# A change to a kernel

A Trainium2 kernel in raw Bass. Each change is traced through the code before it is run; then its result is given, and at the end why.

## The inputs

From the reference program:

~~~python
D_MODEL = 1024
BATCH = 1
SEQ = 512
DEPTH = 1
ROPE_THETA = 500000.0
EPS = 1e-6
Q_BLOCK = 128
NEG = -1e30
MLA_HEADS = 8
MLA_NOPE = 64
MLA_ROPE = 32
MLA_QK = MLA_NOPE + MLA_ROPE
MLA_V = 64
MLA_Q_LORA = 768
MLA_KV_LORA = 256
NSA_HEADS = 8
NSA_KV_GROUPS = 2
NSA_REP = NSA_HEADS // NSA_KV_GROUPS
NSA_HEAD = 64
NSA_ROT = NSA_HEAD // 4
CMP_LEN = 32
CMP_STRIDE = 16
CMP_HIDDEN = 256
SEL_LEN = 64
SEL_TOP = 8
SEL_Q_BLOCK = 64
WINDOW = 256
N_NSA_BRANCH = 3
FORCE_BONUS = 1e4
KV_W = NSA_KV_GROUPS * NSA_HEAD
N_BRANCH = 2
D_FF = -(-8 * D_MODEL // (3 * 256)) * 256
N_MOD = 6
IN_SIZES = (MLA_Q_LORA, MLA_KV_LORA, MLA_ROPE, NSA_HEADS * NSA_HEAD,
            KV_W, KV_W, KV_W, KV_W, KV_W, KV_W,
            NSA_HEADS * N_NSA_BRANCH, D_MODEL, D_MODEL)
D_IN = sum(IN_SIZES)
DEPTH_2 = 2
HEAD_DIM = 64
N_HEADS = D_MODEL // HEAD_DIM
N_HEADS_A = N_HEADS // 4
N_HEADS_B = N_HEADS // 4
N_HEADS_C = N_HEADS - N_HEADS_A - N_HEADS_B
WIDTH_A = N_HEADS_A * HEAD_DIM
def setup_inputs(seed=0):
    out = dict(first_inputs(seed))
    for name, value in second_inputs(seed + 1).items():
        if name != "x":
            out[name + "_2"] = value
    return out
def setup_inputs(seed=0):
    import zlib
    import numpy as np
    out = dict(_drawn_inputs(seed))
    spreads = {}
    factors = {'norm1_gain': 8.0,
     'mla_q_a_gain': 8.0,
     'mla_kv_a_gain': 8.0,
     'mla_q_gain': 8.0,
     'mla_k_gain': 8.0,
     'nsa_q_gain': 8.0,
     'nsa_kc_gain': 8.0,
     'nsa_ks_gain': 8.0,
     'nsa_kw_gain': 8.0,
     'cmp_pos_k': 8.0,
     'cmp_w1_k': 3.048,
     'cmp_w2_k': 3.172,
     'cmp_pos_v': 4.097,
     'norm2_gain': 7.092,
     'g_mix_2': 2.992,
     'lambda_k1_2': 4.108,
     'lambda_q2_2': 2.84,
     'g_diff_2': 42.848,
     'g_ffn_2': 7.945,
     'conv_b_2': 15.498,
     'g_final_2': 22.924}
    for name, (base, spread) in spreads.items():
        noise = np.random.default_rng([zlib.crc32(name.encode()), seed]).standard_normal(out[name].shape)
        drawn = base * np.exp(spread * noise) if base else spread * noise
        out[name] = __import__('jax').numpy.asarray(drawn.astype(out[name].dtype))
    for name, factor in factors.items():
        out[name] = (out[name] * factor).astype(out[name].dtype)
    return out
~~~

## The kernel

This version passes the check below. Parts that the changes do not touch are left out, as marked.

~~~python
import math
from contextlib import ExitStack
import numpy as np
import concourse.bass as bass
from concourse import mybir
D_MODEL, SEQ = 1024, 512
P = 128
KD = D_MODEL // P
TT = SEQ // P
LAYERS = 2
MLA_HEADS, MLA_NOPE, MLA_ROPE, MLA_V = 8, 64, 32, 64
MLA_QK = MLA_NOPE + MLA_ROPE
# ... lines 13 to 21 left out
D_FF = 2816
FB = D_FF // P
SLAB, PIECE = 2048, 512
# ... lines 25 to 33 left out
N_UP, N_DOWN, N_IN2 = D_FF // 128, FB // 2, 12
# ... lines 35 to 55 left out
        self.slot = [j % RING for j in range(total - 4)] + [4, 5, 6, 7]
        self.before, held = [], {}
        for j, slot in enumerate(self.slot):
            self.before.append(held.get(slot))
            held[slot] = j
        self.after = {before: j for j, before in enumerate(self.before) if before is not None}
# ... lines 62 to 72 left out
PAIRS, PLAIN, IN_HALVED = 8, 6, 4
# ... lines 74 to 87 left out
        self.first = (PLAIN + PAIRS) * layer
        self.split_parts = FB * (1 + layer)
        self.whole_hi = self.up + PLAIN - HALVED - 1 - layer - 10 * (1 + layer)
        self.parts = KD * 4 + 4 + (KD + 4) * layer
        self.slot = self.up % 2
# ... lines 93 to 105 left out
COUNTS = [PairCounts(layer) for layer in range(LAYERS)]
IN_ORDER = ("M1", "M2", "M4", "M5", "M6", "M3", "M7")
FORM = {"M4": 3, "M5": 2, "M6": 0, "M7": 1}
class InputCounts:
    def __init__(self, layer):
        self.layer = layer
        self.base = COUNTS[layer].up - N_IN2 - N_WOUT
        self.slot = self.base % 2
# ... lines 114 to 156 left out
def build(nc, xT_d, slabs_d, ada_d, c_d, cols_d, rows_d, consts_d, strips_d, pos_d, cpos_d,
# ... lines 158 to 162 left out
    with ctx:
# ... lines 164 to 167 left out
        xT = sb("xT", [P, KD, SEQ])
        raw = sb("raw", [P, 2, SLAB])
        w_hi = sb("w_hi", [P, 2, SLAB], f32r)
        w_lo = sb("w_lo", [P, 2, SLAB], f32r)
# ... lines 172 to 181 left out
        small = sb("small", [P, 64])
# ... lines 183 to 256 left out
        t3 = at("t3", 49152, [P, KD + 1, SEQ])
# ... lines 258 to 266 left out
        b_hi = at("b_hi", 77824, [P, FB, SEQ], f32r)
        b_lo = at("b_lo", 32768, [P, FB, SEQ], f32r)
# ... lines 269 to 277 left out
        t4 = at("t4", 81920, [P, KD + 1, SEQ])
# ... lines 279 to 287 left out
        ys_hi = [at(f"ys_hi{i}", 81920 + 8192 * i, [P, 4, 256], f32r) for i in range(4)]
        ys_lo = [at(f"ys_lo{i}", 86016 + 8192 * i, [P, 4, 256], f32r) for i in range(4)]
# ... lines 290 to 299 left out
        PS = ctx.enter_context(nc.psum_tensor("PS", [P, 8, 512], f32))
# ... lines 301 to 312 left out
        def col(name, i=0, n=1):
            a = COLS[name][0]
            return cols[:, a + i:a + i + n]
# ... lines 316 to 318 left out
        ident, mean_w = const("ident"), const("mean")
# ... lines 320 to 322 left out
        eps_c = small[:, 0:1]
# ... lines 324 to 333 left out
        hi_done, slab_split, slab_used = sem("hi_done"), sem("slab_split"), sem("slab_used")
# ... lines 335 to 338 left out
        x_ready, sq_ready, mean_ready, root_ready = sem("x_ready"), sem("sq_ready"), sem("mean_ready"), sem("root_ready")
        pair_ready, squares_folded = sem("pair_ready"), sem("squares_folded")
        part_ready, part_hi, part_low = sem("part_ready"), sem("part_hi"), sem("part_low")
        banks_drained, bank_done, bank_free = sem("banks_drained"), sem("bank_done"), sem("bank_free")
# ... lines 343 to 384 left out
        gates_silu, pair_done, b_hi_ready, b_low_ready = (sem("gates_silu"), sem("pair_done"), sem("b_hi_ready"),
                                                          sem("b_low_ready"))
        in_formed, xt_sum, xt_pool, xt_hi = sem("in_formed"), sem("xt_sum"), sem("xt_pool"), sem("xt_hi")
# ... lines 388 to 449 left out
        def _(sp):
# ... lines 451 to 484 left out
            def some_ada(o, part, home, first=None, ks=range(KD)):
                for k in ks:
                    if o + k >= 2:
                        sp.wait_ge(ada_used, o + k - 1)
                    if first and k < 2:
                        sp.wait_ge(*first)
# ... lines 491 to 518 left out
            first = KD * (4 + LAYERS) + 4 + 4 * LAYERS
            for k in range(0, KD, 2):
                sp.wait_ge(part_ready, first + k + 2)
                sp.dma_start(out_d[:, k:k + 2, :], t3[:, k:k + 2, :]).then_inc(stored, 16)
            sp.wait_ge(stored, 16 * KD // 2)
        @block.gpsimd
        def _(pool):
# ... lines 526 to 531 left out
            def split(slot, n, nth, first=False, piece=SLAB, size=SLAB):
                pool.wait_ge(slab_loaded[slot], 16 * nth + 16)
                if not first:
                    pool.wait_ge(slab_used, n - 1)
# ... lines 536 to 551 left out
            def layer_low(layer, ct):
                b11, b12, b21, b22 = (t3[:, k:k + 4, q:q + 256] for k in (0, 4) for q in (0, 256))
                x1, x2, x3, x4 = x_sums
# ... lines 555 to 561 left out
                pool.wait_ge(part_ready, ct.parts + KD)
                nc.gpsimd.tensor_tensor(x1[:], b12, b11, ALU.subtract).then_inc(part_ready, 1)
                pool.drain()
                nc.gpsimd.tensor_tensor(x2[:], b22, x1[:], ALU.subtract).then_inc(part_ready, 1)
                whole_low(ct.up + 4)
                nc.gpsimd.tensor_tensor(x3[:], b22, b12, ALU.subtract).then_inc(part_ready, 1)
                pool.drain()
                nc.gpsimd.tensor_tensor(x4[:], b21, x2[:], ALU.subtract).then_inc(part_ready, 1)
                whole_low(ct.up + 5)
                for n in range(PAIRS):
# ... lines 572 to 575 left out
                    nc.gpsimd.tensor_tensor(w_lo[:, v, 0:1024], raw[:, v, 0:1024], w_hi[:, v, 0:1024].bitcast(f32),
                                            ALU.subtract)
                    low(n, "M7").then_inc(op_pool_low, 1)
# ... lines 579 to 585 left out
                for a, b in ((0, 512), (512, 1024), (1024, 1536), (1536, 2048)):
                    pool.wait_ge(op_hi, ct.highs + 7 * PAIRS + (1 if b < 2048 else 2))
                    last = nc.gpsimd.tensor_tensor(w_lo[:, g, a:b], raw[:, g, a:b], w_hi[:, g, a:b].bitcast(f32),
# ... lines 589 to 593 left out
            def input_low(ct):
                def low(n, what):
                    pool.wait_ge(op_hi, ct.high(n, what))
                    return nc.gpsimd.tensor_tensor(in_ring(w_lo, ct, n, what), in_operand(ct, what),
                                                   in_ring(w_hi, ct, n, what).bitcast(f32), ALU.subtract)
                x3 = in_sums[FORM["M7"]]
                pool.wait_ge(in_formed, KD * (ct.layer + 1))
                nc.gpsimd.tensor_tensor(x3[:], in_form[:, 4:8, 256:512], in_form[:, 0:4, 256:512], ALU.subtract
                                        ).then_inc(xt_pool, 1)
                def release(n):
                    pool.wait_ge(w_summed, ct.sums + 4 * n + 4)
                    pool.drain().then_inc(slab_split, 1)
                for n in range(IN_HALVED):
                    low(n, "M1").then_inc(op_pool_low, 1)
# ... lines 608 to 621 stand in the diff
                    for half in (0, 1):
                        c = slice(1024 * half, 1024 * half + 1024)
                        pool.wait_ge(op_hi, ct.highs + 7 * IN_HALVED + 2 * s + half + 1)
                        last = nc.gpsimd.tensor_tensor(w_lo[:, slot, c], raw[:, slot, c], w_hi[:, slot, c].bitcast(f32),
# ... lines 626 to 629 left out
            def halved_low():
                for j, (what, n) in enumerate(PRODUCTS.order):
                    name = OPERAND[what]
                    if name in ("S1", "S4"):
                        continue
# ... lines 635 to 637 left out
                    nc.gpsimd.tensor_tensor(ring_slot(w_lo, j), operand(j), ring_slot(w_hi, j).bitcast(f32), ALU.subtract
                                            ).then_inc(slab_split if name == "A22" else op_pool_low, 1)
                own.skipped += HALVED + 1
            def split_first(n):
                pool.wait_ge(slab_loaded[n], 16)
                cuts = [slice(a, a + PIECE) for a in range(0, SLAB, PIECE)]
                def low(j):
                    pool.wait_ge(piece_hi, 4 * n + j + 1)
                    nc.gpsimd.tensor_tensor(w_lo[:, n, cuts[j]], raw[:, n, cuts[j]], w_hi[:, n, cuts[j]].bitcast(f32),
                                            ALU.subtract).then_inc(piece_split, 1)
                for j in range(4):
                    nc.gpsimd.tensor_tensor(w_hi[:, n, cuts[j]], raw[:, n, cuts[j]], zero[:, 0:PIECE], ALU.add
# ... lines 650 to 722 left out
            for n in [mlp0] + [mlp0 + N_UP + N_DOWN + layer * PER_LAYER + first for layer in range(LAYERS)
                               for first in (0, N_IN2 + N_WOUT)]:
# ... lines 725 to 728 left out
                for layer, ct in enumerate(COUNTS):
# ... lines 730 to 733 left out
                if n == mlp0:
# ... lines 735 to 739 left out
                    for u in (0, 1):
                        cut = slice(512 * u, 512 * u + 512)
                        if u:
                            pool.wait_ge(op_dve_low, PRODUCTS.dve_low[-1] + 1)
                        low = nc.gpsimd.tensor_tensor(w_lo[:, 0, cut], raw[:, 0, cut], w_hi[:, 0, cut].bitcast(f32),
                                                      ALU.subtract)
# ... lines 746 to 751 stand in the diff
                self.tile = self.value = self.map = self.pair = self.acopies = self.dcopies = 0
                self.turn = self.turn_a = self.turn_d = self.part = self.ffn = self.conv = 0
                self.x = self.free = self.pairs = self.roots = self.mixes = self.folds = 0
        def meeting(name, eng, at_):
# ... lines 756 to 762 left out
        def slab_view(t, slot, k, n):
            return t[:, slot, 0:k * n].rearrange("p (k n) -> p k n", k=k)
# ... lines 765 to 880 left out
        def whole(n, src, w, dst, scale):
# ... lines 882 to 923 left out
        def _(pe):
# ... lines 925 to 930 left out
            def norm(t, residual=True, warm=16):
                ks = (3, 5, 6, 7) if residual else range(KD)
                for k in ks:
                    if residual and k < 6:
                        pe.wait_ge(pair_ready, at_.pairs + 1)
                        at_.pairs += 1
                    else:
                        pe.wait_ge(sq_ready, KD * at_.norms + k + 1)
                    last = nc.tensor.matmul(PS[:, 0, :], mean_w, t[:, k, :], start=not residual and k == 0,
                                            stop=k == ks[-1])
                last.then_inc(mean_ready, 1)
                at_.norms += 1
                for _ in range(warm):
                    nc.tensor.matmul(PS[:, 7 if residual else 3, 0:256], ident, causal[:, 0:256], start=True, stop=True)
            def mean_of_first(t):
                def after(b):
                    if b == KD - 2:
                        pe.wait_ge(pair_ready, at_.pairs + 1)
                        at_.pairs += 1
                        nc.tensor.matmul(PS[:, 0, :], mean_w, t[:, 1, :], start=True, stop=False)
                return after
# ... lines 952 to 955 left out
            def slab_tokens(slot, hi, lo, k0, nk, n, banks, halves, start, stop, ready=None,
                            banks_ready=None, between=None):
                wh, wl = slab_view(w_hi, slot, nk, n), slab_view(w_lo, slot, nk, n)
# ... lines 959 to 986 left out
            def input_halves(ct, t, inside):
# ... lines 988 to 997 left out
                def mean(k):
                    if k == 3:
                        squares_mean(t, 4)
                def product(n, what):
# ... lines 1002 to 1026 left out
                    bank, first = in_bank(n, what), what in ("M1", "M2", "M4", "M5")
                    wh, wl = in_ring(w_hi, ct, n, what), in_ring(w_lo, ct, n, what)
                    for i in (0, 1):
                        out = PS[:, bank, 256 * i:256 * i + 256]
                        for k in range(4):
                            ts = slice(128 * i, 128 * i + 128)
                            if what in FORM:
                                xh, xl = ys_hi[FORM[what]][:, k, ts], ys_lo[FORM[what]][:, k, ts]
                            else:
                                k0, q0 = {"M1": (0, 0), "M2": (4, 0), "M3": (4, 256)}[what]
                                ts = slice(q0 + 128 * i, q0 + 128 * i + 128)
                                xh, xl = f_hi[:, k0 + k, ts], f_lo[:, k0 + k, ts]
                            nc.tensor.matmul(out, xh, wh[:, k, :], start=first and i == k == 0, stop=False,
                                             skip_group_check=True)
# ... lines 1041 to 1057 left out
            def slab_features(slot, nk, n, hi_k, lo_k, bank_of, start, stop, ready=None, bank_ready=None,
                              order=None, banks_signal=False, after=None, first_signal=None):
                wh, wl = slab_view(w_hi, slot, nk, n), slab_view(w_lo, slot, nk, n)
                steps = ([(k, b) for b in order for k in range(nk)] if order
                         else [(k, b) for k in range(nk) for b in range(n // 128)])
                for k, b in steps:
# ... lines 1064 to 1067 left out
                    bs = slice(128 * b, 128 * b + 128)
# ... lines 1069 to 1077 left out
            def project(hi, lo, n, ready, bank_ready=None, after=None, by_bank=1, first=0):
                for s in range(first, n):
                    pe.wait_ge(slab_split, at_.slab + 1)
                    slab_features(at_.slab % 2, 2, 1024, lambda k: hi[:, 2 * s + k, :], lambda k: lo[:, 2 * s + k, :],
# ... lines 1082 to 1084 left out
                                  after=after if s == n - 1 else None)
                    at_.slab += 1
            def project_halves(t):
                base, par = at_.slab, at_.slab % 2
# ... lines 1089 to 1095 left out
                for s in range(N_DOWN):
# ... lines 1097 to 1099 left out
                    slab_features((par + s) % 2, 2, 1024, lambda k: b_hi[:, 2 * s + k, :], lambda k: b_lo[:, 2 * s + k, :],
# ... lines 1101 to 1104 left out
                                  banks_signal=s == N_DOWN - 1)
# ... lines 1106 to 1112 left out
            def up_halves():
# ... lines 1114 to 1119 left out
                for j, (what, n) in enumerate(PRODUCTS.order):
# ... lines 1121 to 1127 left out
                    if n == 0 and what in ("M5", "M6", "M7", "M4"):
                        pe.wait_ge(part_low, at_.part + {"M5": 1, "M6": 3, "M7": 2, "M4": 4}[what])
# ... lines 1130 to 1144 left out
                    if what in ("M6", "M3", "M7"):
                        pe.wait_ge(snapped, 3 * n + {"M6": 1, "M3": 2, "M7": 3}[what])
                    out = PS[:, 4 + n % 2 if what == "M2" else 2 + n % 2 if what in ("M5", "M3") else n % 2, 0:256]
                    wh, wl = ring_slot(w_hi, j), ring_slot(w_lo, j)
                    for k in range(4):
                        xh, xl = moving_half(what, k)
                        first = what in ("M1", "M5", "M2") and k == 0
# ... lines 1152 to 1154 left out
                    last.then_inc(slab_used if what == "M4" else op_used, 1)
# ... lines 1156 to 1162 left out
            def gates():
                ready, par = part_waits(), at_.slab % 2
# ... lines 1165 to 1173 left out
            def early_pair(base, layer):
                def bank_free_of(b):
                    pe.wait_ge(x_ready, at_.x + b + 1)
# ... lines 1177 to 1181 left out
            def up_pairs(layer):
                ct = COUNTS[layer]
                base, par = at_.slab, at_.slab % 2
# ... lines 1185 to 1193 left out
                def product(n, what):
# ... lines 1195 to 1201 left out
                    if n == 0 and what in ("M5", "M6", "M7", "M4"):
                        pe.wait_ge(part_low, x_at + {"M5": 1, "M6": 2, "M7": 3, "M4": 4}[what])
# ... lines 1204 to 1212 left out
                    if what in ("M6", "M3", "M7"):
                        pe.wait_ge(snapped, ct.snaps + 3 * n + {"M6": 1, "M3": 2, "M7": 3}[what])
                    out = PS[:, 5 if what == "M2" else 6 if what in ("M5", "M3") else 4, 0:256]
                    wh, wl = pair_ring(w_hi, ct, n, what), pair_ring(w_lo, ct, n, what)
                    for k in range(4):
                        xh, xl = moving_half(what, k)
                        first = what in ("M1", "M5", "M2") and k == 0
                        nc.tensor.matmul(out, wh[:, k, :], xh, start=first, stop=False, skip_group_check=True)
                        nc.tensor.matmul(out, wh[:, k, :], xl, start=False, stop=False, skip_group_check=True)
                        last = nc.tensor.matmul(out, wl[:, k, :], xh, start=False, stop=k == 3, skip_group_check=True)
                    last.then_inc(slab_used if what == "M4" else op_used, 1)
                def value(n, b):
                    wh, wl = slab_view(w_hi, 1 - ct.slot, 8, 256), slab_view(w_lo, 1 - ct.slot, 8, 256)
                    bs = slice(128 * b, 128 * b + 128)
# ... lines 1227 to 1231 left out
                    for k in range(KD):
                        last = three(PS[:, b, :], wh[:, k, bs], wl[:, k, bs], f_hi[:, k, :], f_lo[:, k, :],
                                     k == 0, k == KD - 1)
                    last.then_inc(slab_used if b else up_first, 1)
                for n in range(PAIRS):
                    for what in SEVEN[:6]:
                        product(n, what)
                    value(n, 0)
                    product(n, "M4")
# ... lines 1241 to 1246 stand in the diff
                def bank_ready(b):
                    if b < 2:
                        pe.wait_ge(conv_ready, ct.feats + FB - 1 + b)
                    elif b == 2:
# ... lines 1251 to 1256 left out
                        pe.wait_ge(c11_taken, ct.taken + PAIRS)
                    else:
                        pe.wait_ge(c12_taken, ct.taken + PAIRS)
                for n in range(N_DOWN):
# ... lines 1261 to 1273 stand in the diff
                for n, it in enumerate(items):
                    src, w = it[0], (P if split else it[1])
                    if ready:
                        ready(n)
# ... lines 1278 to 1498 left out
            wh, wl = slab_view(w_hi, at_.slab % 2, 2, 1024), slab_view(w_lo, at_.slab % 2, 2, 1024)
            for tt in range(TT):
# ... lines 1501 to 1512 left out
                last.then_inc(kv_done if tt < TT - 1 else slab_used, 1)
# ... lines 1514 to 1549 left out
            project(m_hi, m_lo, N_WOUT, part_waits(),
                    lambda b: pe.wait_ge(bank_free, at_.free + 8 + b + 1), mean_of_first(t3), by_bank=2)
# ... lines 1552 to 1562 left out
            for layer in range(LAYERS):
# ... lines 1564 to 1627 left out
                pe.wait_ge(slab_split, at_.slab + 1)
                slab_features(at_.slab % 2, 2, 1024, lambda k: o_hi[:, k, :], lambda k: o_lo[:, k, :],
                              lambda b: b, True, False, ready=lambda k: pe.wait_ge(turned_dve, base + order.index(k) + 1),
                              bank_ready=o2_banks, order=(0, 1, 2, 4, 5, 6, 7, 3), after=last_turn)
                at_.slab += 1
# ... lines 1633 to 1639 stand in the diff
            at_ = Place()
            meet = meeting("act", act, at_)
            A = nc.scalar.activation
            def norm(t, hi, shift=None, residual=True):
                A(small[:, 8:9], eps_c, ACT.Sqrt)
                for k in range(KD):
                    if residual:
                        act.wait_ge(x_ready, at_.x + k + 1)
                    A(PS[:, k, :] if residual and k in (0, 2, 4) else t[:, k, :], xT[:, k, :], ACT.Square
                      ).then_inc(sq_ready, 1)
                if residual:
                    at_.x += KD
                at_.norms += 1
                act.wait_ge(mean_ready, at_.norms)
                at_.roots += 1
                A(t[:, KD, :] if residual else PS[:, 1, :], PS[:, 0, :], ACT.Sqrt, bias=eps_c).then_inc(root_ready, 1)
                if hi is not None:
                    high_parts(t, hi, shift)
            def high_parts(t, hi, shift=None):
                for k in range(KD):
                    act.wait_ge(part_ready, at_.part + k + 1)
                    if shift is None:
                        A(hi[:, k, :], t[:, k, :], ACT.Copy).then_inc(part_hi, 1)
                    else:
                        A(hi[:, k, :], t[:, k, :], ACT.Identity, bias=shift[:, k:k + 1]).then_inc(part_hi, 1)
                at_.part += KD
            def gained(t, hi, gain):
                A(small[:, 8:9], eps_c, ACT.Sqrt)
                for k in range(KD):
                    act.wait_ge(x_ready, at_.x + k + 1)
                    A(PS[:, 5, :] if k == 5 else t[:, k, :], xT[:, k, :], ACT.Square).then_inc(sq_ready, 1)
                    A(hi[:, k, :], xT[:, k, :], ACT.Copy, scale=gain[:, k:k + 1]).then_inc(gain_hi, 1)
                for k in range(KD):
                    A(in_form[:, k, :], xT[:, k, :], ACT.Copy, scale=gain[:, k:k + 1]).then_inc(in_formed, 1)
                at_.x += KD
                at_.norms += 1
                at_.mixes += 1
            def input_halves(ct):
                layer = ct.layer
                def form_high(what, ready, n):
                    act.wait_ge(ready, n)
                    A(ys_hi[FORM[what]][:], in_sums[FORM[what]][:], ACT.Copy).then_inc(xt_hi, 1)
                def high(n, what):
# ... lines 1683 to 1688 left out
                    A(in_ring(w_hi, ct, n, what), in_operand(ct, what), ACT.Copy).then_inc(op_hi, 1)
                def last_high(s, half):
                    m, c = ct.base + N_IN2 - 2 + s, slice(1024 * half, 1024 * half + 1024)
                    act.wait_ge(slab_loaded[m % 2], 16 * (m // 2) + 16)
                    A(w_hi[:, m % 2, c], raw[:, m % 2, c], ACT.Copy).then_inc(op_hi, 1)
# ... lines 1694 to 1698 left out
                act.wait_ge(slab_used, ct.base + 1)
# ... lines 1700 to 1704 left out
                A(tok, tok, ACT.Sqrt, bias=eps_c).then_inc(root_ready, 1)
# ... lines 1706 to 1708 left out
                act.wait_ge(slab_used, ct.base + 2)
# ... lines 1710 to 1714 left out
                for n in range(IN_HALVED):
                    final = n == IN_HALVED - 1
# ... lines 1717 to 1721 left out
                    act.wait_ge(slab_used, ct.slab(n, 0) + 1)
# ... lines 1723 to 1741 left out
                    act.wait_ge(slab_used, ct.slab(n, 1) + 1)
# ... lines 1743 to 1761 left out
            def attend(jobs, ring, also=None, late=None):
# ... lines 1763 to 1765 left out
                for step in range(plan.steps):
                    if step < n:
# ... lines 1768 to 1772 left out
                        A(probs_slot(ring, plan.slots[step], 128 * nb),
                          masked_slot(ring, plan.masks[step], 128 * nb), ACT.Exp,
                          scale=-1.0,
                          bias=negmax[:, step % 8:step % 8 + 1],
# ... lines 1777 to 1800 left out
            def first_mod(k):
                act.wait_ge(mod_summed, k + 1)
                A(mod[:, KD + k:KD + k + 1], mod[:, KD + k:KD + k + 1], ACT.Identity, scale=col("norm1", k),
                  bias=norm1_b[:, k:k + 1])
# ... lines 1805 to 2067 left out
            def mlp(layer):
# ... lines 2069 to 2096 left out
                def high(n, what):
                    j = SEVEN.index(what)
                    if n == 0 and j < 4:
                        act.wait_ge(slab_used, ct.up + PLAIN - 1)
                    elif what == "M2":
                        act.wait_ge(slab_used, ct.gate_slab(n - 1) + 1)
# ... lines 2103 to 2109 left out
                    A(pair_ring(w_hi, ct, n, what), pair_operand(ct, n, what), ACT.Copy).then_inc(op_hi, 1)
# ... lines 2111 to 2113 left out
                def b_high(f):
                    act.wait_ge(prod_ready, ct.feats + f + 1)
                    A(b_hi[:, f, :], a_all[:, f, :], ACT.Copy).then_inc(b_hi_ready, 1)
                def sum_high(i):
                    act.wait_ge(part_ready, at_.part + i + 1)
# ... lines 2119 to 2139 left out
                for n in range(PAIRS):
                    to = g_all[:, n % 2]
                    final = n == PAIRS - 1
                    act.wait_ge(slab_loaded[v], 16 * (ct.value_slab(n) // 2) + 16)
                    act.wait_ge(slab_used, ct.value_slab(n) - 1)
                    for a in (0, 1024):
                        A(w_hi[:, v, a:a + 1024], raw[:, v, a:a + 1024], ACT.Copy).then_inc(hi_done, 1)
# ... lines 2147 to 2159 left out
                    if final:
                        act.wait_ge(slab_loaded[g], 16 * ((ct.up + N_UP) // 2) + 16)
                        act.wait_ge(op_used, ct.used(n, "M7"))
                        A(w_hi[:, g, 0:1536], raw[:, g, 0:1536], ACT.Copy).then_inc(op_hi, 1)
# ... lines 2164 to 2169 left out
                    act.wait_ge(slab_used, ct.gate_slab(n) + 1)
                    A(to[:, 1, 0:256], PS[:, 4, 0:256], ACT.Copy).then_inc(c21_taken, 1)
                    if final:
                        A(w_hi[:, g, 1536:2048], raw[:, g, 1536:2048], ACT.Copy).then_inc(op_hi, 1)
# ... lines 2174 to 2179 left out
                for f in range(2, FB):
                    if f >= 4 and f % 2 == 0:
                        act.wait_ge(slab_used, ct.up + N_UP + f // 2 - 1)
# ... lines 2183 to 2186 left out
            for layer in range(LAYERS):
                gained(t4, f_hi, col("mix", layer * KD, KD))
                input_halves(INPUTS[layer])
                act.wait_ge(lam_summed, layer + 1)
                A(small[:, 4:6], small[:, 4:6], ACT.Exp).then_inc(lam_ready, 1)
# ... lines 2192 to 2202 left out
                act.wait_ge(slab_used, at_.slab)
# ... lines 2204 to 2211 left out
                def o2_also(step):
                    if step == DIFF_SQ:
                        act.wait_ge(out_used, m0 + 8)
                        A(sq_2[:], O2[:, :, 768:1024], ACT.Square).then_inc(diff_sq, 1)
                    if step == DIFF_ROOT:
                        act.wait_ge(diff_sum, layer + 1)
                        A(stats[:, 0:16], stats[:, 0:16], ACT.Sqrt, scale=1.0 / HD, bias=eps_c).then_inc(diff_root, 1)
# ... lines 2219 to 2222 left out
                        n = o2_step[step - 1]
                        o2_high(n, O2_TURNS[n][1])
                attend(two_jobs, (ring_2, ring_x, ring_y), also=o2_also, late=single_turns)
                o2_high(KD - 1, 3)
# ... lines 2227 to 2233 stand in the diff
            at_ = Place()
            meet = meeting("dve", dve, at_)
            V = nc.vector
            def then(_ins):
                dve.drain()
# ... lines 2239 to 2247 left out
            def norm(t, hi, lo, scale, shift=None, kept=None):
                at_.norms += 1
                at_.roots += 1
                dve.wait_ge(root_ready, at_.roots)
                inv = t[:, KD, :] if kept is None else kept[:]
                then(V.reciprocal(inv, t[:, KD, :]))
                scaled(t, hi, lo, inv, scale, shift)
            def scaled(t, hi, lo, inv, scale, shift=None):
                for k in range(KD + 1):
                    if k < KD:
                        V.scalar_tensor_tensor(out=t[:, k, :], in0=xT[:, k, :], scalar=scale[:, k:k + 1],
                                               in1=inv, op0=ALU.mult, op1=ALU.mult
                                               ).then_inc(part_ready, 1)
# ... lines 2261 to 2263 left out
            def banks(use):
                for b in range(8):
                    if b < 7:
                        dve.wait_ge(bank_done, at_.bank + b + 1)
                    else:
                        dve.wait_ge(slab_used, at_.slab)
                    use(b)
                at_.bank += 7
            def residual(n, t, factor=None, gained=None, early=None, layer=None):
# ... lines 2273 to 2285 left out
                def fold(k, n, into=PS[:, 5, :]):
                    dve.wait_ge(sq_ready, KD * at_.norms + n)
# ... lines 2288 to 2291 left out
                def use(k):
# ... lines 2293 to 2297 left out
                    i_.then_inc(x_ready, 1)
# ... lines 2299 to 2302 left out
                    if k in (2, 4, 6) and not folded:
                        pair = k - 2
                        dve.wait_ge(sq_ready, KD * at_.norms + pair + 2)
# ... lines 2306 to 2318 left out
                if folded:
# ... lines 2320 to 2322 left out
                    fold(7, 8, t[:, 7, :]).then_inc(squares_folded, 1)
                if gained is not None:
# ... lines 2325 to 2333 left out
                    dve.wait_ge(mean_ready, at_.norms + 1)
# ... lines 2335 to 2339 left out
                    dve.wait_ge(xt_hi, 4 * at_.mixes + 1)
# ... lines 2341 to 2344 left out
                    dve.wait_ge(root_ready, at_.roots)
                    V.reciprocal(tok, tok)
                    dve.drain().then_inc(tok_inv, 1)
                    dve.wait_ge(xt_hi, 4 * at_.mixes - 2)
# ... lines 2349 to 2721 left out
            def mlp_halves():
# ... lines 2723 to 2725 left out
                x1, x2, x3, x4 = x_sums
# ... lines 2727 to 2783 left out
                def b_low(f):
                    dve.wait_ge(b_hi_ready, f + 1)
                    V.tensor_tensor(b_lo[:, f, :], a_all[:, f, :], b_hi[:, f, :].bitcast(f32), ALU.subtract
                                    ).then_inc(b_low_ready, 1)
# ... lines 2788 to 2823 left out
            def mlp(layer):
# ... lines 2825 to 2841 left out
                def sums(n):
# ... lines 2843 to 2852 left out
                    if n > 0:
                        dve.wait_ge(op_pool_low, ct.low(n - 1, "M7"))
                    V.tensor_tensor(s3, a11, a21, ALU.subtract).then_inc(w_summed, 1)
                def low(n, what):
                    dve.wait_ge(op_hi, ct.high(n, what))
                    V.tensor_tensor(pair_ring(w_lo, ct, n, what), pair_operand(ct, n, what),
                                    pair_ring(w_hi, ct, n, what).bitcast(f32), ALU.subtract).then_inc(op_dve_low, 1)
                def take(n, what, bank, half, q, signal):
# ... lines 2861 to 2864 left out
                    V.tensor_tensor(to, PS[:, bank, 0:256], to, ALU.add).then_inc(signal, 1)
                def b_low(f):
                    dve.wait_ge(b_hi_ready, ct.split_parts + f + 1)
                    V.tensor_tensor(b_lo[:, f, :], a_all[:, f, :], b_hi[:, f, :].bitcast(f32), ALU.subtract
                                    ).then_inc(b_low_ready, 1)
                for b in (0, 1):
                    if b == 0:
                        dve.wait_ge(up_first, ct.first + 2)
                    else:
                        dve.wait_ge(slab_used, at_.slab + 2)
# ... lines 2875 to 2893 left out
                for n in range(PAIRS):
# ... lines 2895 to 2897 left out
                    V.tensor_tensor(w_lo[:, v, 1024:2048], raw[:, v, 1024:2048], w_hi[:, v, 1024:2048].bitcast(f32),
# ... lines 2899 to 2904 left out
                    take(n, "M7", 4, 1, 256, c22_taken)
# ... lines 2906 to 2913 left out
                    product(PLAIN + 2 * n)
                taps(FB - 1)
                product(FB - 1)
                for f in range(2, FB):
# ... lines 2918 to 2925 stand in the diff
                drained = N_IN // 2 + 1 + N_GATE + 5 * layer
                ct = INPUTS[layer]
                chunk_parts = (((0, 8, DIFF), (256, 8, DIFF)), ((256, 4, HD),), ((0, 4, HD),), ((0, 8, HD),), ((0, 8, HD),))
                def rope(chunk):
# ... lines 2930 to 2936 left out
                    if chunk == 3:
                        for i, (a, b) in enumerate((("lq1", "lk1"), ("lq2", "lk2"))):
                            then(V.tensor_tensor_reduce(out=lam_junk[:], in0=row(a, layer * DIFF, DIFF),
                                                        in1=row(b, layer * DIFF, DIFF), scale=1.0, scalar=0.0,
                                                        op0=ALU.mult, op1=ALU.add, accum_out=small[:, 4 + i:5 + i]))
# ... lines 2942 to 2949 left out
                def last_sums(n):
# ... lines 2951 to 2954 left out
                    if n > 0:
                        dve.wait_ge(op_pool_low, ct.low(n - 1, "M7"))
                    V.tensor_tensor(in_s3, blocks["A11"], blocks["A21"], ALU.subtract).then_inc(w_summed, 1)
                def low(n, what):
                    dve.wait_ge(op_hi, ct.high(n, what))
                    V.tensor_tensor(in_ring(w_lo, ct, n, what), in_operand(ct, what),
                                    in_ring(w_hi, ct, n, what).bitcast(f32), ALU.subtract).then_inc(op_dve_low, 1)
# ... lines 2962 to 2968 left out
                dve.wait_ge(slab_used, ct.base + 2)
# ... lines 2970 to 2972 left out
                dve.wait_ge(xt_hi, 4 * layer + 3)
# ... lines 2974 to 2977 left out
                for n in range(IN_HALVED):
# ... lines 2979 to 2994 left out
                    dve.wait_ge(slab_used, ct.slab(n, 1) + 1)
                    take(n, "M7", 1, 1).then_inc(c22_taken, 1)
                    take(n, "M7", 1, 0).then_inc(c21_taken, 1)
# ... lines 2998 to 3013 left out
                then(V.tensor_tensor(lam_c, small[:, 5:6], small[:, 4:5], ALU.subtract))
# ... lines 3015 to 3017 left out
                dve.wait_ge(slab_used, at_.slab)
# ... lines 3019 to 3025 left out
                def o2_also(step):
# ... lines 3027 to 3030 left out
                    if step == DIFF_SCALE:
                        dve.wait_ge(diff_root, layer + 1)
                        then(V.reciprocal(stats[:, 0:16], stats[:, 0:16]))
# ... lines 3034 to 3042 left out
                        o2_low(n, O2_TURNS[n][1])
                attend(two_jobs, (ring_2, ring_x, ring_y), s_banks=3, also=o2_also, late=single_turns)
                o2_low(KD - 1, 3)
                at_.turn += KD
# ... lines 3047 to 3053 stand in the diff
    import concourse.bacc as bacc
    from concourse import mybir
    from concourse.bass_utils import run_bass_kernel_spmd
    arrays = host_arrays({k: np.asarray(v) for k, v in inputs.items()})
# ... lines 3058 to 3065 left out
def host_arrays(a):
# ... lines 3067 to 3077 left out
    cq, ckv, kpe, qn, kc, vc, ks, vs, kw, vw, gn, gm1, gm2 = (w[:, edges[i]:edges[i + 1]] for i in range(13))
    qn = qn.reshape(D_MODEL, GROUPS, REP, HD).transpose(0, 2, 1, 3).reshape(D_MODEL, -1)
    first = np.concatenate([qn, kc, vc, ks, vs, cq, ckv], 1)
# ... lines 3081 to 3086 left out
    stream = slabs(first, 4, 512) + slabs(tail, 4, TAIL) + slabs(a["mla_w_q_b"][0], 2, MLA_HEADS * MLA_QK)
# ... lines 3088 to 3090 left out
    for layer in range(LAYERS):
# ... lines 3092 to 3136 left out
~~~

## The check

Each version is built for the chip and then run in the instruction-level simulator with its race detector on. The run must end, and the outputs must be finite and agree with the reference within bounds. A version can fail by a data race, a semaphore race, a deadlock, NaN or inf, wrong values, a read of memory that it has not written, or a refusal by the build. The simulator fills memory that was never written with NaN and refuses most reads of bytes that still belong to an earlier tile.

## Change 1, to the kernel above

~~~diff
--- before.py
+++ after.py
@@ -608,14 +608,14 @@
                     if n > 0:
                         release(n)
                     low(n, "M2").then_inc(op_pool_low, 1)
+                    if n == 0:
+                        pool.wait_ge(xt_hi, 4 * ct.layer + 4)
+                        nc.gpsimd.tensor_tensor(ys_lo[FORM["M7"]][:], x3[:], ys_hi[FORM["M7"]][:].bitcast(f32),
+                                                ALU.subtract)
                     low(n, "M4").then_inc(op_pool_low, 1)
                     if n == 0:
                         release(n)
                     release(n)
-                    if n == 0:
-                        pool.wait_ge(xt_hi, 4 * ct.layer + 4)
-                        nc.gpsimd.tensor_tensor(ys_lo[FORM["M7"]][:], x3[:], ys_hi[FORM["M7"]][:].bitcast(f32),
-                                                ALU.subtract)
                     low(n, "M7").then_inc(op_pool_low, 1)
                 for s in (0, 1):
                     slot = (ct.slot + s) % 2
@@ -746,6 +746,13 @@
                     low.then_inc(slab_split, 1)
                     at += 1
             run(at, N_SLABS)
+            squares0, folds0 = KD * (2 + 2 * LAYERS), 2 * LAYERS
+            for half, n in ((0, KD), (1, KD - 2)):
+                q = slice(256 * half, 256 * half + 256)
+                for k in range(1, n):
+                    pool.wait_ge(sq_ready, squares0 + KD * half + k + 1)
+                    nc.gpsimd.tensor_tensor(t3[:, 0, q], t3[:, 0, q], t3[:, k, q], ALU.add).then_inc(squares_folded, 1)
+                    pool.drain()
         class Place:
             def __init__(self):
                 self.meets = self.slab = self.drain = self.norms = self.bank = 0
@@ -1241,6 +1248,35 @@
                     value(n, 1)
                 at_.part += 4
                 at_.slab += N_UP
+            def closing_halves(slot, s, t):
+                wh, wl = slab_view(w_hi, slot, 2, 1024), slab_view(w_lo, slot, 2, 1024)
+                x0 = KD * (2 * LAYERS + 1)
+                def half_mean(half, ks, bank):
+                    for k in ks:
+                        if k == 0:
+                            pe.wait_ge(squares_folded, at_.folds + (KD - 1 if half == 0 else 2 * KD - 4))
+                        else:
+                            pe.wait_ge(sq_ready, KD * at_.norms + KD * half + k + 1)
+                        last = nc.tensor.matmul(PS[:, bank, 0:256], mean_w, t[:, k, 256 * half:256 * half + 256],
+                                                start=k == ks[0], stop=k == ks[-1], skip_group_check=True)
+                    last.then_inc(mean_ready, 1)
+                for half in (0, 1):
+                    q = slice(256 * half, 256 * half + 256)
+                    for b in range(KD):
+                        bs = slice(128 * b, 128 * b + 128)
+                        for k in (0, 1):
+                            if half == b == 0:
+                                pe.wait_ge(b_low_ready, COUNTS[LAYERS - 1].split_parts + 2 * s + k + 1)
+                            xh, xl = b_hi[:, 2 * s + k, q], b_lo[:, 2 * s + k, q]
+                            nc.tensor.matmul(PS[:, b, q], wh[:, k, bs], xh, start=False, stop=False, skip_group_check=True)
+                            nc.tensor.matmul(PS[:, b, q], wh[:, k, bs], xl, start=False, stop=False, skip_group_check=True)
+                            last = nc.tensor.matmul(PS[:, b, q], wl[:, k, bs], xh, start=False, stop=k == 1,
+                                                    skip_group_check=True)
+                        last.then_inc(slab_used if half == 1 and b == KD - 1 else bank_done, 1)
+                        if half == 1 and b == 3:
+                            pe.wait_ge(x_ready, x0 + KD + 1)
+                            half_mean(0, (0,), 0)
+                half_mean(1, (0, 6, 7), 1)
             def project_pairs(t, mean, layer):
                 ct = COUNTS[layer]
                 base, par = at_.slab, at_.slab % 2
@@ -1261,13 +1297,15 @@
                     pe.wait_ge(slab_split, base + n + 1)
                     if n == 0:
                         pe.wait_ge(b_low_ready, ct.split_parts + 2)
+                    if mean and n == N_DOWN - 1:
+                        closing_halves((par + n) % 2, n, t)
+                        continue
                     slab_features((par + n) % 2, 2, 1024, lambda k: b_hi[:, 2 * n + k, :], lambda k: b_lo[:, 2 * n + k, :],
-                                  lambda b: b, n == 0, n == N_DOWN - 1,
+                                  lambda b: b, n == 0, n == (N_DOWN - 2 if mean else N_DOWN - 1),
                                   ready=(lambda k: pe.wait_ge(b_low_ready, ct.split_parts + 2 * n + k + 1)) if n else None,
                                   bank_ready=bank_ready if n == 0 else None,
                                   order=(3, 7, 5, 6, 4, 0, 1, 2) if n == 0 else range(KD) if n == N_DOWN - 1 else None,
-                                  banks_signal=n == N_DOWN - 1,
-                                  after=mean_of_first(t) if n == N_DOWN - 1 and mean else None)
+                                  banks_signal=n == N_DOWN - 1)
                 at_.slab += N_DOWN
             def turn(items, split=False, bank0=0, ready=None):
                 counts = None if split else turned_counts(items)
@@ -1633,7 +1671,6 @@
                 project(o_hi, o_lo, N_WOUT, lambda k: pe.wait_ge(turned_dve, base + order.index(k) + 1),
                         None, first=1)
                 mlp(t4 if layer < LAYERS - 1 else t3, layer == LAYERS - 1, layer)
-            norm(t3, warm=0)
             meet()
         @block.scalar
         def _(act):
@@ -2227,7 +2264,19 @@
                 at_.turn += KD
                 at_.slab += N_WOUT
                 mlp(layer)
-            norm(t3, None)
+            A(small[:, 8:9], eps_c, ACT.Sqrt)
+            def half_root(half):
+                q = slice(256 * half, 256 * half + 256)
+                act.wait_ge(mean_ready, at_.norms + half + 1)
+                A(PS[:, 2, q], PS[:, half, 0:256], ACT.Sqrt, bias=eps_c).then_inc(root_ready, 1)
+            for half in (0, 1):
+                q = slice(256 * half, 256 * half + 256)
+                for k in range(KD):
+                    act.wait_ge(x_ready, at_.x + KD * half + k + 1)
+                    A(t3[:, k, q], xT[:, k, q], ACT.Square).then_inc(sq_ready, 1)
+                    if half == 1 and k == 3:
+                        half_root(0)
+            half_root(1)
             meet()
         @block.vector
         def _(dve):
@@ -2918,8 +2967,10 @@
                     b_low(f)
                 at_.slab += N_UP
                 following = layer + 1
-                residual(N_DOWN, t4 if following < LAYERS else t3, None,
-                         col("mix", following * KD, KD) if following < LAYERS else None)
+                if following < LAYERS:
+                    residual(N_DOWN, t4, None, col("mix", following * KD, KD))
+                else:
+                    at_.slab += N_DOWN
             mlp_halves()
             for layer in range(LAYERS):
                 at_.slab += N_IN2
@@ -3047,7 +3098,29 @@
                 at_.turn_a += KD
                 residual(N_WOUT, t3, early=col("ffn", layer * KD, KD), layer=layer)
                 mlp(layer)
-            norm(t3, None, None, col("final", 0, KD))
+            def half_inverse(half):
+                q = slice(256 * half, 256 * half + 256)
+                dve.wait_ge(root_ready, at_.roots + half + 1)
+                then(V.reciprocal(PS[:, 2, q], PS[:, 2, q]))
+            for half in (0, 1):
+                q = slice(256 * half, 256 * half + 256)
+                for b in range(KD):
+                    if half == 1 and b == KD - 1:
+                        dve.wait_ge(slab_used, at_.slab)
+                    else:
+                        dve.wait_ge(bank_done, at_.bank + KD * half + b + 1)
+                    V.tensor_tensor(xT[:, b, q], xT[:, b, q], PS[:, b, q], ALU.add).then_inc(x_ready, 1)
+                    if half == 1 and b == 4:
+                        half_inverse(0)
+            def scale_part(k, q):
+                return V.scalar_tensor_tensor(out=t3[:, k, q], in0=xT[:, k, q], scalar=col("final", 0, KD)[:, k:k + 1],
+                                              in1=PS[:, 2, q], op0=ALU.mult, op1=ALU.mult)
+            whole, first, second = slice(0, 512), slice(0, 256), slice(256, 512)
+            for k in range(4):
+                scale_part(k, first)
+            half_inverse(1)
+            for k in range(KD):
+                scale_part(k, second if k < 4 else whole).then_inc(part_ready, 1)
             meet()
 def kernel(**inputs):
     import numpy as np
~~~

### Trace

1. The hunks in order.
- Pool `input_low`: the `ys_lo[FORM["M7"]]` subtract and its `xt_hi` wait move ahead of `low(n, "M4")` and the releases.
- Pool tail: folds squares into `t3[:, 0, q]`, waits on `sq_ready`, increments `squares_folded`.
- PE `closing_halves`: last down slab in two 256-column halves of banks 0 to 7, means into `PS[:, 0, 0:256]` and `PS[:, 1, 0:256]`; `bank_done`, `slab_used`, `mean_ready`.
- PE `project_pairs`: calls it at n = 10, moves `stop` to n = 9, drops `mean_of_first`.
- PE: final `norm(t3, warm=0)` removed.
- ACT: half squares into `t3`, roots into `PS[:, 2, q]`.
- DVE `mlp`: last `residual` replaced by `at_.slab += N_DOWN`.
- DVE tail: residual adds per half, reciprocal in `PS[:, 2, q]`, scaling into `t3`, `part_ready`.

2. Does the moved Pool wait close a cycle? For n = 0 Pool now waits for `xt_hi >= 4 * layer + 4` before `low(0, "M4")` and both `release(0)`. `xt_hi` comes from ACT `form_high`, and the M7 form needs `xt_pool`, which Pool raises earlier. The position of the fourth `form_high` among ACT's `slab_used` waits (`ct.base + 1`, `ct.base + 2`, `ct.slab(n, 0) + 1`, `ct.slab(n, 1) + 1`) lies in lines left out, so no cycle can be shown. The consumer signal `low(n, "M7").then_inc(op_pool_low, 1)` still follows the write.

3. Signal counts of `closing_halves`. Half 0 gives 8 `bank_done` (b = 0 to 7), half 1 gives 7 more and one `slab_used`. With B = `at_.bank`, DVE waits for B+1 to B+8 in half 0, B+9 to B+15 in half 1, then `slab_used >= at_.slab`, which the new else branch advanced by 11. These agree. `x_ready` receives 16 increments, and ACT waits for `at_.x + 1` to `at_.x + 16`. PE `mean_ready` gives two increments, matched by `at_.norms + half + 1`; ACT `root_ready` gives two, matched by `at_.roots + half + 1`.

4. Pool constants. `squares0 = 8 * 6 = 48` means six earlier sets of squares. The printed calls give `gained` twice, and the `norm1`, `norm2` and two feed-forward norms account for four more, although those calls are partly left out. Pool waits for 50 to 56 in half 0 and 58 to 62 in half 1, giving 7 + 5 = 12 folds. PE waits for `at_.folds + 7` and `at_.folds + 12`, since 2 * 8 - 4 = 12. Half 1 adds squares 6 and 7 by matmul after `sq_ready` 63 and 64. `folds0` is unused. Each add is followed by `pool.drain()`, which orders the chain on `t3[:, 0, q]`.

5. `x0 = 8 * 5 = 40`: five earlier residuals (first MLP, then per layer attention and MLP, less the last) give 40. `pe.wait_ge(x_ready, x0 + KD + 1)` is 49, the DVE add of half 1, b = 0. So the mean matmul into bank 0 starts after both DVE reads of bank 0. Its `start=True` clears bank 0's bits only after bank 0's half-1 accumulation finished at b = 0. The mean into bank 1 waits for `squares_folded` + 12, behind `sq_ready` 62 and `x_ready` 54, after the DVE read of bank 1 (count 50). No cycle forms here: fold 7 needs only half-0 squares.

6. Accumulation state. n = 0 opens all banks with start; n = 9 now carries `stop=True`, and the closing matmuls continue with `start=False` and `skip_group_check=True`. The Trainium skill, PSUM — Partial Sum Buffer, states that the last flag leaves the written bits set, so the sums continue correctly.

7. Are the halves kept apart by bank? PE order is half 0, b = 0 to 7, then half 1, b = 0 to 7. DVE runs `V.tensor_tensor(xT[:, b, q], xT[:, b, q], PS[:, b, q], ALU.add)` for half 0, b = 0 after `bank_done >= B+1`, reading bank 0 columns 0:256. PE then writes `PS[:, 0, 256:512]` at half 1, b = 0. The only waits in the loop are `b_low_ready` at `half == b == 0` and `x_ready` 49 after half 1, b = 3. So PE's writes to banks 0, 1, 2 and 3 in half 1 have no wait on `x_ready` 41 to 44, the DVE reads of the same banks. The increment `bank_done` B+1 orders the read after the half-0 write only; nothing orders it against the half-1 write.

8. Do disjoint columns make that safe? All 128 partitions are written and read, so every quadrant is shared. The Trainium skill, PSUM — Partial Sum Buffer, states that a TensorE write and a VectorE read on one bank and quadrant collide even at disjoint columns, and that guarding must be by bank. The pair in step 7 is therefore an unordered bank access on every schedule, first at bank 0. Banks 4 to 7 are closed: the wait for 49 precedes PE's half-1 writes there and follows DVE reads 45 to 48 on the DVE's in-order queue.

9. Bank 2 afterwards. `half_root(0)` writes `PS[:, 2, 0:256]` after ACT's wait for `x_ready` 52, later than both DVE reads of bank 2 (43 and 51), so it is ordered. `half_inverse(0)` follows `root_ready`. `half_root(1)` writes `PS[:, 2, 256:512]` after `mean_ready` + 2, which follows `sq_ready` 64 and `x_ready` 56. Right after issuing add 56, DVE runs four `scale_part(k, first)` reading `PS[:, 2, 0:256]`, with no increment and no wait against that ACT write. This is a second unordered pair on one bank, ACT write against DVE read.

10. `t3` and `xT`. `scale_part(0..3, first)` overwrites half-0 squares after `root_ready` + 1, which follows the mean, the folds and the squares. Second-half writes follow `half_inverse(1)`. The first scales read only half-0 `xT`, drained by `then` in `half_inverse(0)`. Eight `part_ready` increments match the store's `first + k + 2`. `t3` at 49152 lies inside `b_lo` (32768 to 77824): `t3[:, k]` covers `b_lo` rows 8 + k, that is 8 to 16. The closing matmuls read rows 20 and 21, so no overlap with live data arises; earlier rows were consumed before `bank_done` B+1.

11. Operands. Each DVE instruction has one PSUM tensor input, PSUM writes are fp32, and Pool touches only SBUF. No new buffer is allocated.

12. Weighing. The counts agree and the values would be right if address ranges alone decided. The missing order in steps 7 and 8 between PE's half-1 writes and DVE's half-0 reads of banks 0 to 3 holds on every schedule and is met before the bank 2 pair of step 9. The moved Pool wait of step 2 comes earlier in time, but the printed lines show no cycle. The forecast is a data race, a PSUM bank conflict at bank 0 in `closing_halves`.

Verdict before the run: it fails with a data race (chance of passing: 27 in 100).

### Result

The version failed with a data race.

~~~text
PsumBankConflict: PSUM bank conflict (core 0): PE WRITE(PS) and the earlier DVE READ(PS) both use PSUM bank 0, partitions 0-31, and nothing orders them: the earlier instruction is DVE instruction #2157 and engine PE is only synchronized with DVE instructions through #2156.
Prior Instruction I-23265 : DVE TensorTensor wait:S[bank_done]>=50 out=[dt.float32@xT_set:[[4096, 128], [1, 256]]] in=[dt.float32@xT_set:[[4096, 128], [1, 256]], dt.float32@PS_set:[[4096, 128], [1, 256]]] op=AluOpType.add  update:S[x_ready]++1
Current Instruction I-15194 :  PE Matmult out=[dt.float32@PS_set+256:[[4096, 128], [1, 256]]] in=[dt.float32r@b_hi_112_set+10496:[[11264, 128], [1, 256]], dt.float32r@w_hi_set:[[4096, 128], [1, 128]]] start_tensor_calc=False stop_tensor_calc=False tile_size=(128, 128) tile_position=(0, 0) 
~~~

## Trying a fix

Step 7 found it: DVE #2157 is the half-0 add of bank 0, raising `x_ready` to 41; the PE write at `PS_set+256` reads `b_hi` 10496, row 20, half 1. PE needs `x_ready` per bank. Step 9's bank 2 pair needs a separate bank.

~~~diff
--- before.py
+++ after.py
@@ -1265,4 +1265,6 @@
                     for b in range(KD):
                         bs = slice(128 * b, 128 * b + 128)
+                        if half == 1:
+                            pe.wait_ge(x_ready, x0 + b + 1)
                         for k in (0, 1):
                             if half == b == 0:
@@ -2269,5 +2271,5 @@
                 q = slice(256 * half, 256 * half + 256)
                 act.wait_ge(mean_ready, at_.norms + half + 1)
-                A(PS[:, 2, q], PS[:, half, 0:256], ACT.Sqrt, bias=eps_c).then_inc(root_ready, 1)
+                A(PS[:, 2 + half, q], PS[:, half, 0:256], ACT.Sqrt, bias=eps_c).then_inc(root_ready, 1)
             for half in (0, 1):
                 q = slice(256 * half, 256 * half + 256)
@@ -3102,5 +3104,5 @@
                 q = slice(256 * half, 256 * half + 256)
                 dve.wait_ge(root_ready, at_.roots + half + 1)
-                then(V.reciprocal(PS[:, 2, q], PS[:, 2, q]))
+                then(V.reciprocal(PS[:, 2, q], PS[:, 2 + half, q]))
             for half in (0, 1):
                 q = slice(256 * half, 256 * half + 256)
~~~

Waits for 41 to 48 put each half-1 write after the half-0 read of its bank; those adds need only half-0 `bank_done`, so no cycle forms. The second root goes to bank 3, last read at `x_ready` 52, before 56; DVE alone then writes its reciprocal into bank 2. The remaining risk is a hidden count, such as `at_.folds` on PE or `squares0`, which rests on left-out lines. A pass is likely. Chance of passing: 80 in 100.

The patched version passed the check.

The simulator reports neither pair, and the hidden counts hold there; the patched version was not run on a chip. It cures the fault. Half 1 waits per bank for the DVE's half-0 read, and its waits for 45 to 48 add no order, because the wait for 49 comes first. The change is kept whole. The bank 3 edits were not tested alone, so their need is not proven by a run. Step 9's pair must be ordered or kept apart, but it does not need a separate bank, as the try says: the four early scales placed after `half_inverse(1)` would be ordered behind the second root as well (not run).

## Why change 1 failed

The rule is that of the Trainium skill, PSUM — Partial Sum Buffer: accesses by two engines to one bank and quadrant must be ordered, even at disjoint columns. Before the change, `order=range(KD)` finished each bank of the last slab before signalling it, so PE did not return to a bank for a second half.

The same rule covers a ScalarE write beside a VectorE read, the pair of step 9, which no run reported.

On a chip (not run), an overlap in time can raise `PSUM_COLLISION` and can corrupt the read; only timing keeps the two apart.

The trace in hindsight. Steps 7 and 8 decided it. Step 7's "The only waits in the loop are `b_low_ready` … and `x_ready` 49" is false: `half_mean(0, (0,), 0)` also waits for `squares_folded` at `at_.folds + 7`; it follows half 1, b = 3, so the finding stands. Step 5's list of residuals (first MLP, then attention and MLP per layer, less the last) adds up to 1 + 4 − 1 = 4, not five, so it leaves one out; `x0 = KD * (2 * LAYERS + 1)` is still 40. Step 2's cycle doubt rested on left-out lines; the patched version keeps the moved wait and ends in the simulator. Steps 4 and 5 inferred six square sets and five residuals from partly hidden calls; the pass agrees with 48 and 40. Step 9's bank 2 pair is absent from the patched version.

To carry over. When a matmul output is split into column halves of one PSUM bank and the first half is released to a reader early, check that the second half's writes to each bank are ordered after that bank's read, for instance by a wait on it or on a later compute instruction or drain of the reading engine, wherever the two share a quadrant. Apply the same check to ScalarE and VectorE sharing halves of one bank.
